# Conditioned transformer layer: two attention branches and a gated convolutional feed-forward

A Trainium2 kernel in Tile, and a series of changes to it. Each change is traced through the code, then its result is given.

The kernel streams weights through `items`: `weights` loads raw tiles on the sync queue (`LOADS` = 5), and `process` splits most of them into an F32R high part and residue, so that three matmuls stand for one fp32 product. Attention, its gates and projections come first, then a feed-forward of 44 up-projection tiles (`wui`), whose down-projection runs as products over block sums in `early_products`, in the loops over `ai`, `dci` and `ci` and, for the late items, after them. Semaphores and slots come from the framework, which tracks accesses per tile; only the sync queue is under `manual_schedule`. Most `[P, 512]` working tiles share tag `z` with `NZ` = 58 slots. The eight halves in `x1`, 16 KiB per partition, are among them: `zp` (116), `stg` (44), `u2p` (32) and `cbc` with `gt` (8) make 200 KiB, and the Trainium skill's page "SBUF — State Buffer" gives about 208 KiB as usable, so no other pool has room.

## The inputs

The reference program's inputs, by name, type and shape:

~~~text
x: float32 [1, 512, 1024]
c: float32 [1, 1024]
w_ada: float32 [1024, 6144]
b_ada: float32 [6144]
w_in: float32 [1024, 5128]
b_forget: float32 [8]
w_fox_proj: float32 [512, 1024]
w_sb_proj: float32 [512, 1024]
w_o: float32 [1024, 1024]
ln1_g: float32 [1024]
ln1_b: float32 [1024]
w_up: float32 [1024, 5632]
conv_w: float32 [3, 5632]
conv_b: float32 [5632]
w_down: float32 [2816, 1024]
ln2_g: float32 [1024]
ln2_b: float32 [1024]
~~~

## The kernel

This version passes the check below. Parts that the changes do not touch are left out, as marked.

~~~python
from contextlib import ExitStack
import concourse.bass as bass
import concourse.tile as tile
from concourse import mybir
from concourse.masks import make_identity
from concourse._compat import with_exitstack
F32 = mybir.dt.float32
F32R = mybir.dt.float32r
BF16 = mybir.dt.bfloat16
AF = mybir.ActivationFunctionType
ALU = mybir.AluOpType
AX = mybir.AxisListType
PSUM = bass.MemoryType.PSUM
P = 128
T = 512
D = 1024
KT = D // P
NB = T // P
DFF = 2816
FT = DFF // P
FP = FT // 2
H = T // 2
NH = 8
ALPHA = 2.0 ** 0.25
EPS = 1e-5
NEG = -1.0e30
W1C = 904
NG = 5
PAIRS = [(1, p) for p in range(4)] + [(0, p) for p in range(4)]
TILES = [(c, p) for p in range(1, 8) for c in "qk"]
TILES += [("sb", j) for j in range(NG, KT)] + [("fox", j) for j in range(KT)]
NZ = 58
LOADS = 5
WBUFS = 3
AHEAD = 2
NSPLIT = 3
LATE = 6
EARLY = 2
WARM = 14
CUT = 5
FILL = (15, 18, 18), (11, 11, 11)
@with_exitstack
def layer_kernel(ctx: ExitStack, tc: tile.TileContext, out, xT, x, cT, crow, wa0, wa1, bcol, bgt, w1, wct, wv, bf,
                 wp, wo, lncol, lnrow, wup, cwb, wdp):
    nc = tc.nc
    ctx.enter_context(tc.manual_schedule(engines={nc.sync.engine}))
    V, S, G, PE = nc.vector, nc.scalar, nc.gpsimd, nc.tensor
    cons = ctx.enter_context(tc.tile_pool(name="cons", bufs=1))
    t13 = [tc.dram_tile([P, 1024], F32, name=f"t13_{p}") for p in range(FP)]
    wgt = [tc.dram_tile([P, 512], F32, name=f"wgt_{q}") for q in range(LATE)]
    stg = ctx.enter_context(tc.tile_pool(name="stg", bufs=1))
    pp = ctx.enter_context(tc.tile_pool(name="pp", bufs=8, space=PSUM))
    zp = ctx.enter_context(tc.tile_pool(name="zp", bufs=1))
    st0 = ExitStack()
    early = st0.enter_context(tc.tile_pool(name="early", bufs=1))
    cnt = [0]
    def nm(s):
        cnt[0] += 1
        return f"{s}_{cnt[0]}"
    def bank():
        return pp.tile([P, 512], F32, name=nm("ps"), tag="ps")
    def paced(start, after):
        d = mybir.DependencyInfo(mybir.DependencyClass.Sync, mybir.DependencyReason.DATA)
        tc.add_manual_dep(start.ins, after.ins.name, d, reason="paced")
    def const(shape, dt, s):
        return cons.tile(shape, dt, name=s, tag=s)
    def fl(ap):
        return ap.bitcast(F32)
    def hi_of(o, i, scale=1.0):
        S.activation(o, i, AF.Copy, scale=scale)
    def lo_of(o, i, hi):
        return V.tensor_tensor(o, i, fl(hi), ALU.subtract)
    cbc = const([P, D], F32, "cbc")
    cbr = early.tile([1, 512], F32, name="cbr", tag="cbr")
# ... lines 75 to 79 left out
    warm = early.tile([P, 512], BF16, name="warm", tag="warm")
# ... lines 81 to 102 left out
    def z(dt, s, shape=(P, 512)):
        return zp.tile(list(shape), dt, name=nm(s), tag="z", bufs=NZ)
    def mm3(ps, wh, wl, ah, al, first, last):
        PE.matmul(ps, wh, ah, start=first, stop=False)
        PE.matmul(ps, wh, al, start=False, stop=False)
        return PE.matmul(ps, wl, ah, start=False, stop=last)
    items = []
    state = {"load": 0, "proc": 0}
    def add_item(src, proc, cols=1024):
        items.append([src, proc, cols, None, None])
        return len(items) - 1
    def weights(i, ahead=AHEAD):
        while state["load"] < min(len(items), i + LOADS):
            it = items[state["load"]]
            it[3] = stg.tile([P, 1024], F32, name=nm("raw"), tag="raw", bufs=LOADS)
            c = 0
            for src in it[0] if isinstance(it[0], list) else [it[0]]:
                w = src.shape[-1]
                nc.sync.dma_start(it[3][:, c : c + w], src)
                c += w
            state["load"] += 1
            while state["proc"] <= state["load"] - LOADS:
                process()
        while state["proc"] < min(len(items), i + 1 + ahead):
            process()
        return items[i][4]
    def process():
        it = items[state["proc"]]
        if state["proc"] < EARLY:
            with tc.issue_after(state["k" if state["proc"] else "after"].ins):
                it[4] = it[1](it[3])
        else:
            it[4] = it[1](it[3])
        state["proc"] += 1
    def split_proc(r, cols=1024):
        h = stg.tile([P, 1024], F32R, name=nm("wh"), tag="wh", bufs=WBUFS)
        l = stg.tile([P, 1024], F32R, name=nm("wl"), tag="wl", bufs=WBUFS)
        state["hi"] = S.activation(h[:, 0:cols], r[:, 0:cols], AF.Copy)
        lo_of(l[:, 0:cols], r[:, 0:cols], h[:, 0:cols])
        return h, l
    uh, ul, w1s, mods = [], [], [], []
    grp = [bank() for _ in range(8)]
    pend = {}
    fpad = early.tile([P, KT, P], F32R, name="fpad", tag="fpad")
    G.memset(fl(fpad), 0.0)
    PE.matmul(grp[0], ones[0:1, :], cbr, start=True, stop=True)
    S.activation(cbc[:, 512:1024], grp[0], AF.Copy)
    for n in range(WARM):
        PE.matmul(grp[5], warm[:, 0:P], warm, start=True, stop=True)
    def mod_sum(w, col, wt, c, e):
        o = modr[:, w, col, e : e + 1]
        return V.scalar_tensor_tensor(wt[:, c], wt[:, c], 1.0, cbc[:, c], ALU.mult, ALU.mult, accum_out=o)
    def mod_col(w, col, wt):
        mod_sum(w, col, wt, slice(0, D), 0)
        b, o = bcols[:, w, col : col + 1], modc[:, w, col : col + 1]
        return V.tensor_tensor(o, modr[:, w, col, 0:1], b, ALU.add)
    def first_load(j):
        wa = [early.tile([P, D], F32, name=nm("wa"), tag="wa", bufs=5) for _ in range(2)]
        r = stg.tile([P, 1024], F32, name=nm("raw"), tag="raw", bufs=LOADS)
        xt = z(F32, "xt")
        if j == 0:
# ... lines 164 to 169 left out
            nc.sync.dma_start(r[:, 384:W1C], w1[j][:, 384:W1C])
        else:
            nc.sync.dma_start(wa[0], wa0[j, 0])
            nc.sync.dma_start(r[:, 0:W1C], w1[j])
# ... lines 174 to 179 left out
    def first_acc(j):
        wa = pend[j][0]
        if j == 0:
# ... lines 183 to 188 left out
            for q in range(2):
                raw = modr[:, q, j, :]
                state["modc"] = V.scalar_tensor_tensor(modc[:, q, j : j + 1], raw[:, 0:1], raw[:, 1:2], bcols[:, q, j : j + 1], ALU.add, ALU.add)
        else:
            mod_col(0, j, wa[0])
            state["modc"] = mod_col(1, j, wa[1])
    def first_split(j):
        r = pend[j][2]
        h = stg.tile([P, 1024], F32R, name=nm("wh"), tag="wh", bufs=WBUFS)
        l = stg.tile([P, 1024], F32R, name=nm("wl"), tag="wl", bufs=WBUFS)
        hi_of(h[:, 0:W1C if j else 384], r[:, 0:W1C if j else 384])
        pend[j][2:] = [h, l, r]
    def first_pad(j):
        h, l, r = pend[j][2:]
        if j == 0:
            hi_of(h[:, 384:W1C], r[:, 384:W1C])
            c = slice(384, W1C)
            lo_of(l[:, c], r[:, c], h[:, c])
        f = slice(W1C - NH, W1C)
        hi_of(fpad[:, j, 0:NH], r[:, f])
        lo_of(fpad[:, j, 64 : 64 + NH], r[:, f], h[:, f])
    def first_mod(j):
        wa, xt = pend[j][0:2]
# ... lines 212 to 214 left out
        if j:
            h, l, r = pend[j][2:]
            with tc.issue_after(state["modc"].ins):
                state["after"] = lo_of(l[:, 0:W1C], r[:, 0:W1C], h[:, 0:W1C])
            with tc.issue_after(u.ins):
                u = state["u"] = S.activation(xt, xt, AF.Identity, bias=sh, scale=sc)
            with tc.issue_after(state["after"].ins):
                state["after"] = lo_of(b, xt, a)
        else:
            h, l, r = pend[j][2:]
            ts = V.tensor_scalar(xt, xt, sc, sh, ALU.mult, ALU.add)
            with tc.issue_after(ts.ins):
                ts = lo_of(l[:, 0:384], r[:, 0:384], h[:, 0:384])
            with tc.issue_after(ts.ins):
                state["after"] = lo_of(b, xt, a)
        with tc.issue_after(u.ins), tc.issue_after(state["after"].ins):
            first_pad(j)
        uh.append(a)
        ul.append(b)
    def first_ops(j, g):
        h, l = pend[j][2:4]
        a, b = uh[j], ul[j]
        if g == 7:
            return [(fpad[:, j, :], a), (fpad[:, j, :], b)]
        c = slice(g * P, (g + 1) * P)
        return [(h[:, c], a), (l[:, c], a), (h[:, c], b)]
    def first_mm(j, gs):
        ops = [(g, n, m) for g in gs for n, m in enumerate(first_ops(j, g))]
        if j < KT - 1:
            ops.sort(key=lambda o: o[1] + 3 * (o[0] == 7))
        for g, n, (w, u) in ops:
            PE.matmul(grp[g], w, u, start=j == 0 and n == 0, stop=j == KT - 1 and n == (1 if g == 7 else 2))
    for j in range(2):
        first_load(j)
# ... lines 249 to 251 left out
    for j in range(KT):
# ... lines 253 to 263 left out
        if j < KT - 1:
            first_mm(j, range(5, 8))
        else:
            first_mm(j, (2, 0, 1, 7, 3, 4, 5, 6))
    st0.close()
    st2 = ExitStack()
    att = st2.enter_context(tc.tile_pool(name="att", bufs=1, reuse_waits="tile"))
    OFS = ((0, 0), (2, 0), (0, 128), (1, 0))
    SEG = (((0, 128), (128, 512)), ((0, 512),), ((0, 256),))
    ptc = [[att.tile([P, 512], F32R, name=f"ptc{i}{e}", tag=f"ptc{i}{e}") for e in range(2)] for i in range(2)]
    for e in ptc:
        for t in e:
            G.memset(fl(t[:, 0:128]), 0.0)
    s2t = [att.tile([68, 512], F32R, name=f"s2_{i}", tag=f"s2_{i}") for i in range(4)]
    m2t = [att.tile([68, 512], F32R, name=f"m2_{i}", tag=f"m2_{i}") for i in range(4)]
    for t in s2t:
        G.memset(fl(t[64:68, :]), 1.0)
        G.memset(fl(t[64:66, :]), -1.0)
    for t in m2t:
        G.memset(fl(t[64:68, :]), 0.0)
    chi = att.tile([NH, 2, 512], F32R, name="chi", tag="chi")
    fq = [z(F32, "fq", (NH, 512)) for i in range(2)]
    def forget_evac():
        S.activation(fq[0], grp[7][64 : 64 + NH, :], AF.Copy)
        V.scalar_tensor_tensor(fq[1], grp[7][0:NH, :], bfs, fq[0], ALU.add, ALU.add)
    def forget(after):
        with tc.issue_after(after.ins):
            S.activation(fq[0], fq[1], AF.Abs)
            S.activation(fq[0], fq[0], AF.Exp, scale=-1.0)
            S.activation(fq[0], fq[0], AF.Ln, bias=1.0)
        V.scalar_tensor_tensor(fq[1], fq[1], 0.0, fq[0], ALU.min, ALU.subtract)
        V.tensor_tensor_scan(fq[0], ones[0:NH, 0:1].broadcast_to([NH, 512]), fq[1], 0.0, ALU.mult, ALU.add)
        hi_of(chi[:, 0, :], fq[0])
        lo_of(chi[:, 1, :], fq[0], chi[:, 0, :])
        gated.append(True)
        for h in range(4):
# ... lines 300 to 302 left out
    def decay_rows(h):
        n = slot_free(idx(0, h))
        if h < 4:
            G.memset(fl(m2t[n][64:68, :]), 1.0)
        G.dma_start(s2t[n][66:68, :], chi[h : h + 1, :, :])
        G.dma_start(m2t[n][64:66, :], chi[h : h + 1, :, :])
# ... lines 309 to 311 left out
    def slot_free(n):
        assert n < 4 or n - 4 in scored
        return n % 4
    def idx(br, h):
        return h if br == 1 else NH + h
    def q_evac(br, p, ps):
        for hh in range(2):
            h = 2 * p + hh
            r = slice(64 * hh, 64 * hh + 64)
            s1 = z(F32R, "s1")
            hi_of(s1[0:64, :], ps[r, :], 0.125)
            d = hd.setdefault((br, h), {})
            d["s1"] = s1
            if br == 0:
                s2 = s2t[slot_free(idx(br, h))]
                hi_of(s2[0:64, :], ps[r, :], 0.125)
                d["s2"] = s2
            else:
                d["s2"] = s1
        for hh in range(2):
            r = slice(64 * hh, 64 * hh + 64)
            s1 = hd[(br, 2 * p + hh)]["s1"]
            V.scalar_tensor_tensor(s1[64:128, :], ps[r, :], 0.125, fl(s1[0:64, :]), ALU.mult, ALU.subtract)
    def k_evac(br, p, ps):
        for hh in range(2):
            h = 2 * p + hh
            r = slice(64 * hh, 64 * hh + 64)
            m1 = z(F32R, "m1")
            hi_of(m1[0:64, :], ps[r, :])
            hi_of(m1[64:128, :], ps[r, :])
            d = hd.setdefault((br, h), {})
            d["m1"], d["m2"] = m1, m2t[slot_free(idx(br, h))]
        for hh in range(2):
            r = slice(64 * hh, 64 * hh + 64)
            d = hd[(br, 2 * p + hh)]
            state["k"] = lo_of(d["m2"][0:64, :], ps[r, :], d["m1"][0:64, :])
    def v_evac(br, j, half, ps):
        vv = z(F32R, "vv")
        v3 = vv.rearrange("s (p q d) -> s p q d", q=4, d=64)
        p3 = ps[:, half * 256 : (half + 1) * 256].rearrange("s (p q d) -> s p q d", q=2, d=64)
        hi_of(v3[:, :, 0::3, :], p3)
        lo_of(v3[:, :, 1:3, :], p3, v3[:, :, 0::3, :])
        vt[(br, j, half)] = vv
    def v_part(br, h, j):
        o = ((h // 2) % 2) * 256 + (h % 2) * P
        return vt[(br, j, h // 4)][:, o : o + P]
    vbk, vfi = {}, []
    def v_proc(r):
        h, l = split_proc(r)
        items[vfi[0]].append(state["hi"])
        return h, l
# ... lines 363 to 380 left out
    def proj(n, after):
        ps = bank()
        h, l = weights(n)
        for k in range(KT):
            c = slice(k * P, (k + 1) * P)
            mm3(ps, h[:, c], l[:, c], uh[k], ul[k], k == 0, k == KT - 1)
            yield 3
        after(ps)
    def stage_a(br, h):
        d = hd[(br, h)]
        bk = [bank(), bank(), bank()]
        def scores(i):
            b, o = OFS[i]
            w = max(256, (i + 1) * P)
            tb = slice(i * P, (i + 1) * P)
            PE.matmul(bk[b][:, o : o + w], d["s1"][:, tb], d["m1"][:, 0:w], start=True, stop=False)
            PE.matmul(bk[b][:, o : o + w], d["s2"][0:68, tb], d["m2"][0:68, 0:w], start=False, stop=br == 1)
        def mask(i):
            b, o = OFS[i]
            if br == 0:
                PE.matmul(bk[b][:, o + i * P : o + i * P + P], identb, mska, start=False, stop=True)
# ... lines 402 to 410 left out
        if br == 0:
            sm = att.tile([P, 12], F32, name=nm("sm"), tag="sm", bufs=3)
# ... lines 413 to 439 left out
    TRL = (((0, 0), (0, 1), (0, 2), (0, 3)), ((1, 1), (1, 2), (1, 3)), ((3, 3), (2, 2), (2, 3)))
# ... lines 441 to 459 left out
    AVL = ((0, 0, 0, 0, 512), (1, 1, 0, 128, 384), (2, 2, 256, 256, 256), (3, 2, 0, 256, 256))
# ... lines 461 to 478 left out
    def gt_tile(i):
        t = cons.tile([P, D], F32, name=f"gt{i}", tag="gt")
        nc.sync.dma_start(t, bgt[i : i + 1, :].broadcast_to([P, D]))
        return t
    gt = [None, None]
    ada_st = {}
    def ada_proc(n):
        def f(r):
            if 8 <= n < 24:
                mod_col(2 + (n - 8) // 8, n % 8, r)
                return
            g, q = n // 4, n % 4
            if q == 0:
                ada_st[g] = z(F32, "ac2")
                V.tensor_scalar_mul(ada_st[g], r[:, 0:512], cTs[:, 0:1])
            acc = ada_st[g]
            for e in range(2):
                k = 2 * q + e
                if k > 0:
                    V.scalar_tensor_tensor(acc, r[:, e * 512 : (e + 1) * 512], cTs[:, k : k + 1], acc, ALU.mult, ALU.add)
        return f
    def ada_split(g, n):
        weights(n, 0)
        acc = ada_st[g]
        ah, al = z(F32R, "ach"), z(F32R, "acl")
        hi_of(ah, acc)
        lo_of(al, acc, ah)
        ada_st[g] = ah, al
        yield 0
    def ada_sum(g):
        ah, al = ada_st.pop(g)
        ps = bank()
        i = 0 if g < 2 else 1
        if gt[i] is None:
            gt[i] = gt_tile(i)
        PE.matmul(ps, onesr, ah, start=True, stop=False)
        PE.matmul(ps, onesr, al, start=False, stop=True)
        t = gt[i][:, (g % 2) * 512 : (g % 2 + 1) * 512]
        V.scalar_tensor_tensor(t, ps, 1.0, t, ALU.add, ALU.add)
        yield 4
    sg, ma, wps = {}, {}, {}
    def gate_after(br, j):
        def f(ps):
            sg[(br, j)] = z(F32, "sg")
            S.activation(sg[(br, j)], ps, AF.Sigmoid)
        return f
    def bproj(br, j, n, after):
        ps = bank()
        h, l = weights(n)
        for q in range(4):
            c = slice(((j % 2) * 4 + q) * P, ((j % 2) * 4 + q + 1) * P)
            mm3(ps, h[:, c], l[:, c], yh[(br, q)], yl[(br, q)], q == 0, q == 3)
            yield 3
        m = sg.pop((br, j))
        V.tensor_tensor(m, ps, m, ALU.mult)
        after(m)
    woh, wol = [], []
    def wo_proc(r):
        G.tensor_tensor(r, r, gt[0], ALU.mult)
        h = [z(F32R, "woh") for _ in range(2)]
        l = [z(F32R, "wol") for _ in range(2)]
        for e in range(2):
            c = slice(e * 512, (e + 1) * 512)
            hi_of(h[e], r[:, c])
            lo_of(l[e], r[:, c], h[e])
        woh.append(h)
        wol.append(l)
    def scale_proc(q):
        def f(r):
            V.tensor_tensor(r[:, 0:512], r[:, 0:512], gt[1][:, 512:1024], ALU.mult)
            G.dma_start(wgt[q], r[:, 0:512])
        return f
    def wdc_proc(r):
        h = [z(F32R, "wdh") for _ in range(2)]
        l = [z(F32R, "wdl") for _ in range(2)]
        for e in range(2):
            c = slice(e * 512, (e + 1) * 512)
            state["last"] = S.activation(h[e], r[:, c], AF.Copy)
            lo_of(l[e], r[:, c], h[e])
        return h, l
    def split_cols(cols):
        def f(r):
            return split_proc(r, cols)
        return f
# ... lines 563 to 565 left out
    def add_ada(n=1):
        for _ in range(n):
            if skip[0]:
                skip[0] -= 1
            elif adas[0] < 24:
                add_item(wa1[adas[0]], ada_proc(adas[0]))
                adas[0] += 1
                if adas[0] in (4, 8):
                    stream.append((ada_split, (adas[0] // 4 - 1, len(items) - 1)))
                    sums.append([len(stream) + 3, adas[0] // 4 - 1])
    marks = {}
    seq = PAIRS
    def add_proj(n, after):
        stream.append((proj, (add_item(wct[TILES.index(n)], split_proc), after)))
        flush_sum(len(stream))
    def flush_sum(n):
        if sums and n >= sums[0][0]:
            stream.append((ada_sum, (sums.pop(0)[1],)))
    wpi = {}
    def add_bproj(br, j, after):
        if j % 2 == 0:
            wpi[br] = add_item(wp[br, j // 2], split_proc)
        stream.append((bproj, (br, j, wpi[br], after)))
    def add_pair(p):
        br, pr = seq[p]
        for c, ev in (("q", q_evac), ("k", k_evac)):
            if (c, p) in TILES:
                add_proj((c, p), lambda ps, ev=ev: ev(br, pr, ps))
                marks[(p, c)] = len(stream)
                add_ada(p > 1)
    def add_values(br, ada):
        for j in range(4):
            late = br == 0 and j == 2
            n = add_item(wv[br, j], v_proc if late else split_proc)
            if late:
                vfi.append(n)
            stream.append((vgroup, (br, j, n)))
            add_ada(ada)
    def add_gate(br, j):
        add_proj(("sb" if br == 1 else "fox", j), gate_after(br, j))
        add_ada()
    gb = list(range(NG, KT))
    add_pair(1)
    add_values(1, 1)
    marks["v1"] = len(stream)
    add_pair(2)
    add_gate(1, gb.pop(0))
    add_pair(3)
    add_gate(1, gb.pop(0))
    add_pair(4)
    marks["vf"] = len(stream) + 2
    add_values(0, 0)
    add_gate(1, gb.pop(0))
    add_pair(5)
    marks["y1"] = len(stream)
    bj = list(range(KT))
    for p, nb in (6, 3), (7, 5):
        add_pair(p)
# ... lines 624 to 627 left out
    def merge(j):
        def f(m):
            G.tensor_tensor(m, m, ma[j], ALU.add)
            a, b = z(F32R, "mh"), z(F32R, "ml")
            hi_of(a, m)
            lo_of(b, m, a)
            mh.append(a)
            ml.append(b)
        return f
    wos = [0]
    def add_wo():
        if wos[0] < KT:
            add_item(wo[wos[0]], wo_proc)
            wos[0] += 1
    for j in range(3):
        add_gate(0, j)
    marks["y0"] = len(stream)
    flush_sum(1 << 30)
    for j in range(KT):
# ... lines 647 to 653 left out
    while wos[0] < KT:
        add_wo()
    last_wo = len(items) - 1
    cur = {"n": 0, "g": None}
    lim = [0]
    def fill(n):
        while n > 0:
            if cur["g"] is None:
                if cur["n"] >= lim[0]:
                    return
                f, a = stream[cur["n"]]
                cur["g"] = f(*a)
            try:
                n -= next(cur["g"])
            except StopIteration:
                cur["g"] = None
                cur["n"] += 1
    def fill_to(mark):
        while cur["n"] < mark:
            fill(3)
# ... lines 674 to 689 left out
    for n, (b, h) in enumerate(heads):
        f1, f2, f3 = FILL[n // 8]
        if n + 2 < 16:
            if n == 6:
                fill_to(marks["vf"])
                forget(items[vfi[0]][5])
            if n % 2 == 0:
                fill_to(marks[(n // 2 + 1, "k")])
# ... lines 698 to 709 left out
        if n == 15:
            lim[0] = len(stream)
        fill(f3)
    fill(1 << 30)
    st2.close()
    st3 = ExitStack()
    u2p = st3.enter_context(tc.tile_pool(name="u2p", bufs=1, reuse_waits="tile"))
    u2h = u2p.tile([P, KT, 512], F32R, name="u2h", tag="u2h")
    u2l = u2p.tile([P, KT, 512], F32R, name="u2l", tag="u2l")
# ... lines 719 to 721 left out
    bm = const([P, KT], F32, "bm")
    V.scalar_tensor_tensor(gm, lnc[:, 0, :], -0.5, modc[:, 3, :], ALU.mult, ALU.mult)
    V.tensor_tensor(bm, lnc[:, 1, :], modc[:, 3, :], ALU.mult)
    V.tensor_tensor(bm, bm, modc[:, 2, :], ALU.add)
    epsc = const([P, 1], F32, "epsc")
    G.memset(epsc, EPS)
    def ln_stats(st):
        mv = cons.tile([P, 8], F32, name=nm("mv"), tag="mv", bufs=2)
        V.bn_aggr(mv[:, 0:2], st)
        v, s, y, t = mv[:, 2:3], mv[:, 3:4], mv[:, 4:5], mv[:, 5:6]
        S.activation(s, mv[:, 1:2], AF.Sqrt, bias=epsc)
        V.tensor_scalar_add(v, mv[:, 1:2], EPS)
        V.reciprocal(y, s)
        V.scalar_tensor_tensor(t, y, y, v, ALU.mult, ALU.mult)
        V.scalar_tensor_tensor(y, t, -3.0, y, ALU.add, ALU.mult)
        return mv[:, 0:1], y
    def ln_row(n):
        t = [z(F32, "lnr") for _ in range(2)]
        for e in range(2):
            nc.sync.dma_start(t[e], lnrow[n : n + 1, e * 512 : (e + 1) * 512].broadcast_to([P, 512]))
        if n % 2 == 0:
            for e in range(2):
                S.activation(t[e], t[e], AF.Copy, scale=-0.5 * ALPHA)
        else:
            for e in range(2):
                S.activation(t[e], t[e], AF.Copy, scale=ALPHA)
        return t
    cw = const([P, 2 * FT, 4], F32, "cw")
    nc.sync.dma_start(cw, cwb)
    x1 = []
# ... lines 752 to 766 left out
    def o_norm(i):
        xn, ps2 = o_st.pop(i)
        st = cons.tile([P, 2, 6], F32, name=nm("st"), tag="st", bufs=2)
        for e in range(2):
            ps = ps2[e]
            V.scalar_tensor_tensor(xn[e], xn[e], ALPHA, ps, ALU.mult, ALU.add)
            V.bn_stats(st[:, e, :], xn[e])
        mu, rs = ln_stats(st)
        for e in range(2):
            V.tensor_scalar(xn[e], xn[e], mu, rs, ALU.subtract, ALU.mult)
        x1.append(xn)
    def o_turn(i):
# ... lines 779 to 785 left out
        for q in range(4):
            c = slice(q * P, (q + 1) * P)
            S.activation(ufs[0][:, c], pts[0][:, c], AF.Identity, bias=bm[:, q : q + 1], scale=gm[:, q : q + 1])
            V.tensor_scalar(ufs[1][:, c], pts[1][:, c], gm[:, q + 4 : q + 5], bm[:, q + 4 : q + 5], ALU.mult, ALU.add)
        for e in range(2):
            uf = ufs[e].rearrange("p (a b) -> p a b", b=P)
            hi_of(u2h[:, 4 * e : 4 * e + 4, tb], uf)
            lo_of(u2l[:, 4 * e : 4 * e + 4, tb], uf, u2h[:, 4 * e : 4 * e + 4, tb])
    def o_x1(i, e):
        if not lnr:
            lnr.extend([ln_row(0), ln_row(1)])
        V.tensor_tensor(x1[i][e], x1[i][e], lnr[0][e], ALU.mult)
        V.tensor_tensor(x1[i][e], x1[i][e], lnr[1][e], ALU.add)
    def pair_proc(k):
        def f(r):
            b, d = items[k][4], [r[:, 0:512], r[:, 512:1024]]
            s = [b[:, 0:512], b[:, 512:1024]]
            V.tensor_tensor(s[0], s[0], s[1], ALU.add)
            V.tensor_tensor(s[1], s[1], d[0], ALU.add)
            V.tensor_tensor(d[0], d[0], s[0], ALU.add)
            V.tensor_tensor(d[1], d[1], d[0], ALU.add)
            w = wdc_proc(r)
            with tc.issue_after(state["last"].ins):
                S.dma_start(t13[pi.index((k, k + 1))], b)
            return w
        return f
    wui, wai, pi = [], {}, []
    def add_pair_items(p):
        k = add_item(wdp[p][:, 0:1024], lambda r: r)
        pi.append((k, add_item(wdp[p][:, 1024:2048], pair_proc(k))))
    for n in range(2 * FT):
        wui.append(add_item(wup[n], split_proc))
        if n % 4 == 3 and adas[0] < 32:
            add_item(wa1[adas[0]], ada_proc(adas[0]))
            wai[adas[0]] = len(items) - 1
            adas[0] += 1
        if n >= 6 and n % 4 == 2:
            add_pair_items((n - 6) // 4)
        if n >= 2 * FT - LATE:
            q = n - 2 * FT + LATE
            add_item(wdp[FP - LATE + q][:, 1024:1536], scale_proc(q), 512)
    ai, dci, cli, ci = [], [], [], []
    def add_late():
        if len(cli) < LATE:
            q = len(cli)
            cli.append(add_item([wgt[q], wdp[FP - LATE + q][:, 1536:2048]], wdc_proc))
    for p in range(FP):
        ai.append(add_item([wdp[p][:, 0:512], t13[p][:, 0:512]], split_proc))
        if p == 0:
            add_pair_items(FP - 1)
        if p in (3, 7):
            add_late()
    for p in range(0, FP, 2):
        ws = [t13[q][:, 512:1024] for q in range(p, min(p + 2, FP))]
        dci.append(add_item(ws, split_cols(512 * len(ws)), 512 * len(ws)))
        if p >= 2:
            add_late()
    for p in range(FP - LATE):
        ci.append(add_item(wdp[p][:, 1024:2048], split_proc))
    def up_mm(ps, h, l, ts):
        for k in range(KT):
            c = slice(k * P, (k + 1) * P)
            m = mm3(ps[:, ts], h[:, c], l[:, c], u2h[:, k, ts], u2l[:, k, ts], k == 0, k == KT - 1)
        return m
    weights(last_wo, 0)
    for ks in (range(CUT), range(CUT, KT)):
        for i in range(2):
# ... lines 853 to 855 left out
    for i in range(2, NB):
        o_mm(i, range(KT))
        o_norm(i)
        for t in ((0, 1), (2,))[i - 2]:
            o_turn(t)
    weights(wui[0], 0)
    bks = [bank() for n in range(NSPLIT)]
    for n in range(NSPLIT):
        wt = weights(wui[n], 1 if n + 1 < NSPLIT else 0)
        up_mm(bks[n], wt[0], wt[1], slice(0, 256))
        if n == NSPLIT - 2:
            o_turn(3)
    hs, ops, s4s = [], [], []
    lo, hi = slice(0, H), slice(H, T)
    top = [slice(i * P, (i + 1) * P) for i in range(2)]
    bot = [slice(H + i * P, H + (i + 1) * P) for i in range(2)]
    def blocks(e, o):
        g = z(F32, "sg1")
        if len(ops) % 2 == 0:
            s4s.append(z(F32, "sg4"))
        s4 = s4s[-1][:, lo if len(ops) % 2 == 0 else hi]
        ops.append([e, o, g, s4])
        V.tensor_tensor(g[:, lo], e[:, hi], e[:, lo], ALU.subtract)
        V.tensor_tensor(g[:, hi], o[:, lo], e[:, lo], ALU.subtract)
        V.tensor_tensor(e[:, lo], g[:, hi], e[:, hi], ALU.add)
        V.tensor_tensor(s4, o[:, hi], e[:, lo], ALU.subtract)
        yield
        fh, fo = z(F32R, "fh"), z(F32R, "fo")
        for d, t in ((lo, e), (hi, o)):
            hi_of(fh[:, d], t[:, lo])
            lo_of(fo[:, d], t[:, lo], fh[:, d])
        ops[-1] += [fh, fo]
        yield
    def product(ps, ah, al, bh, bl, first, last):
        PE.matmul(ps, ah, bh, start=first, stop=False)
        PE.matmul(ps, ah, bl, start=False, stop=False)
        return PE.matmul(ps, al, bh, start=False, stop=last)
    yz = []
    def early_products(p):
        if p == 0:
            yz.extend([[bank() for _ in range(2)] for _ in range(2)])
        h, l = weights(pi[p][1])
        fh, fo = ops[p].pop(4), ops[p].pop(4)
        for a, rows in enumerate((top, bot)):
            for i in range(2):
                product(yz[a][i], fh[:, rows[i]], fo[:, rows[i]], h[a], l[a], p == 0, p == FP - 1)
    hc = []
    for n in range(2 * FT):
        if n < NSPLIT:
            h, l = items[wui[n]][4]
            ps = bks[n]
            up_mm(ps, h, l, slice(256, 512))
        else:
            ps = bank()
            h, l = weights(wui[n], max(AHEAD, wui[min(n + 1, 2 * FT - 1)] - wui[n]))
            up_mm(ps, h, l, slice(0, 512))
            if n % 2 == 0 and 6 <= n < 22:
                o_x1((n - 6) // 4, n // 2 % 2 == 0)
            if n >= 6 and n % 4 == 2:
                early_products((n - 6) // 4)
            if n in (20, 33):
                g = 6 if n == 20 else 7
                list(ada_split(g, wai[4 * g + 3]))
            if n in (22, 34):
                list(ada_sum(6 if n == 22 else 7))
        t = z(F32, "cv")
        hc.append(t)
        S.activation(t, ps, AF.Identity, bias=cw[:, n, 3:4], scale=cw[:, n, 2:3])
        V.scalar_tensor_tensor(t[:, 1:], ps[:, 0:511], cw[:, n, 1:2], t[:, 1:], ALU.mult, ALU.add)
        V.scalar_tensor_tensor(t[:, 2:], ps[:, 0:510], cw[:, n, 0:1], t[:, 2:], ALU.mult, ALU.add)
        if n > 3:
            next(work, None)
        if n % 2 == 1:
            g, v = hc
            hc = []
            S.activation(g, g, AF.Silu)
            V.tensor_tensor(g, g, v, ALU.mult)
            hs.append(g)
            if n % 4 == 3:
                work = blocks(*hs)
                hs = []
                next(work)
    list(work)
    st3.close()
    fin = ctx.enter_context(tc.tile_pool(name="fin", bufs=1, reuse_waits="tile"))
    def fine(s):
        return fin.tile([P, 512], F32, name=nm(s), tag="fz", bufs=12)
    r = x1
    g0, g1 = gt[1][:, 0:512], gt[1][:, 512:1024]
    def half(w, e):
        return [t[:, e * 512 : (e + 1) * 512] for t in w]
    def gated(i, e, t, src, op=ALU.add):
        V.tensor_tensor(t, src, (g0, g1)[e], ALU.mult)
        V.tensor_tensor(r[i][e], r[i][e], t, op)
    def halves(a):
        t = z(F32R, "hv")
        hi_of(t[:, lo], a)
        lo_of(t[:, hi], a, t[:, lo])
        return t
    X, W = [[bank() for _ in range(2)] for _ in range(2)]
    for p in range(FP):
        e, o, g, s4 = ops[p][0:4]
        ends = p == 0, p == FP - 1
        e = ops[p][0] = halves(e[:, hi])
        gh, gl = z(F32R, "gh"), z(F32R, "gl")
        hi_of(gh, g)
        lo_of(gl, g, gh)
        ops[p][2] = gh, gl
        w = weights(ai[p])
        for i in range(2):
            product(X[i], e[:, top[i]], e[:, bot[i]], *half(w, 0), *ends)
        for i in range(2):
            m = product(W[i], gh[:, bot[i]], gl[:, bot[i]], *half(w, 1), *ends)
        if p == 0:
            early_products(FP - 1)
            y, z2 = [[fine(n) for _ in range(2)] for n in ("y", "z2")]
            for i in range(2):
                S.activation(y[i], yz[0][i], AF.Copy)
                S.activation(z2[i], yz[1][i], AF.Copy)
        if p == 5:
            lnr = []
            for i in range(2):
                t = fin.tile([P, D], F32, name=f"ln2_{i}", tag=f"ln2_{i}")
                paced(G.dma_start(t, lnrow[2 + i : 3 + i, :].broadcast_to([P, D])), m)
                lnr.append(t)
    p1, u2 = [[fine(n) for _ in range(2)] for n in ("p1", "u2")]
    def change():
        for i in range(2):
            S.activation(p1[i], X1[i], AF.Copy)
        for i in range(2):
            V.tensor_tensor(u2[i], p1[i], y[i], ALU.subtract)
            V.tensor_tensor(y[i], u2[i], W1[i], ALU.add)
    X1, W1 = X, W
    Z = [bank() for _ in range(2)]
    wc = {}
    def stat_tile():
        return cons.tile([P, 3, 6], F32, name=nm("st"), tag="st3", bufs=2)
    def tail(i, st, pieces, eng):
        tb = slice(i * P, (i + 1) * P)
        mu, rs = ln_stats(st[:, 0 : len(pieces), :])
        for e, c0, c1 in pieces:
            c = slice(e * 512 + c0, e * 512 + c1)
            v = r[i][e][:, c0:c1]
            V.scalar_tensor_tensor(v, v, mu, lnr[0][:, c], ALU.subtract, ALU.mult)
        for e, c0, c1 in pieces:
            c = slice(e * 512 + c0, e * 512 + c1)
            v = r[i][e][:, c0:c1]
            V.scalar_tensor_tensor(v, v, rs, lnr[1][:, c], ALU.mult, ALU.add)
            eng.dma_start(out[tb, c], v)
    for n, k in enumerate(dci):
        w = weights(k)
        for a in range(2):
            p = 2 * n + a
            if p < FP:
                gh, gl = ops[p][2]
                for i in range(2):
                    m = product(Z[i], gh[:, top[i]], gl[:, top[i]], *half(w, a), p == 0, p == FP - 1)
                ops[p][1:] = [halves(ops[p][1][:, hi]), halves(ops[p][3])]
        if n == 0:
            change()
        if n == 2:
            S.activation(lnr[0], lnr[0], AF.Copy, scale=-0.5)
        if n in (3, 4):
            gated(n - 1, 0, p1[n - 3], p1[n - 3])
    X, W = [[bank() for _ in range(2)] for _ in range(2)]
    c22, u3 = [[fine(n) for _ in range(2)] for n in ("c22", "u3")]
    for i in range(2):
        V.tensor_tensor(c22[i], y[i], Z[i], ALU.add)
        V.tensor_tensor(u3[i], u2[i], Z[i], ALU.add)
    for i in range(2):
        gated(i, 1, c22[i], c22[i], ALU.subtract)
        V.tensor_tensor(u3[i], u3[i], z2[i], ALU.add)
        gated(i, 0, u3[i], u3[i])
    def first_rows(i):
        st = stat_tile()
        for e in range(2):
            V.bn_stats(st[:, e, :], r[i][e])
        tail(i, st, [(0, 0, 512), (1, 0, 512)], G)
    for p in range(FP - LATE):
        o, sp = ops[p][1:3]
        w = weights(ci[p])
        for i in range(2):
            product(X[i], o[:, top[i]], o[:, bot[i]], *half(w, 1), p == 0, False)
        for i in range(2):
            product(W[i], sp[:, top[i]], sp[:, bot[i]], *half(w, 0), p == 0, p == FP - LATE - 1)
        if p % 2 == 0 and p < 4:
            first_rows(p // 2)
    for q in range(LATE):
        wc[q] = weights(cli[q])
    for i in range(2):
        V.tensor_tensor(u2[i], W[i], y[i], ALU.subtract)
        gated(2 + i, 1, u2[i], u2[i])
    for i in range(2):
        st = stat_tile()
        pieces = [(0, 0, 512), (1, 0, 512)] if i == 0 else [(0, 0, 512), (1, 0, 256), (1, 256, 512)]
        for n, (e, c0, c1) in enumerate(pieces):
            ps = bank()[:, 0 : c1 - c0] if e else X[i]
            for q in range(LATE):
                t = ops[FP - LATE + q][2 - (e == 0)]
                product(ps, t[:, top[i]], t[:, bot[i]], wc[q][0][1 - e][:, c0:c1], wc[q][1][1 - e][:, c0:c1], e == 1 and q == 0, q == LATE - 1)
            v = r[2 + i][e][:, c0:c1]
            if e:
                V.tensor_tensor(v, v, ps, ALU.add)
            else:
                gated(2 + i, 0, p1[i], ps)
            V.bn_stats(st[:, n, :], v)
        tail(2 + i, st, pieces, nc.sync)
def _pack(inputs):
    import numpy as np
    a = {k: np.ascontiguousarray(v) for k, v in inputs.items()}
    c = np.ascontiguousarray
    w_in, w_ada = a["w_in"], a["w_ada"]
# ... lines 1068 to 1080 left out
    def col(kind, n):
        if kind in ("sb", "fox"):
            return (4104 if kind == "sb" else 3080) + n * P
        br, p = PAIRS[n]
        return 1544 * br + 512 * "qkv".index(kind) + p * P
# ... lines 1086 to 1097 left out
    r["lnrow"] = c(np.stack([a["ln1_g"], a["ln1_b"], a["ln2_g"], a["ln2_b"]]))
    wu = a["w_up"].reshape(KT, P, 2, FT, P)
    r["wup"] = c(wu.transpose(3, 2, 1, 0, 4).reshape(2 * FT, P, D))
    cwb = np.concatenate([a["conv_w"], a["conv_b"][None]], axis=0).reshape(4, 2, FT, P)
    r["cwb"] = c(cwb.transpose(3, 2, 1, 0).reshape(P, 2 * FT, 4))
    wd = a["w_down"].reshape(FP, 2, P, 2, 512)
    b11, b12, b21, b22 = [wd[:, m, :, n] for m in range(2) for n in range(2)]
    r["wdp"] = c(np.concatenate([b11, b12, b22, b21], axis=2))
    return r
_NAMES = ["xT", "x", "cT", "crow", "wa0", "wa1", "bcol", "bgt", "w1", "wct", "wv", "bf", "wp", "wo", "lncol", "lnrow",
          "wup", "cwb", "wdp"]
def kernel(**inputs):
    import concourse.bacc as _bacc
# ... lines 1111 to 1115 left out
    for n in _NAMES:
        v = packed[n]
        arrays[f"in_{n}"] = v
        args.append(nc.dram_tensor(f"in_{n}", v.shape, mybir.dt.from_np(v.dtype), kind="ExternalInput").ap())
    o = nc.dram_tensor("out_0", (T, D), F32, kind="ExternalOutput").ap()
# ... lines 1121 to 1125 left out
~~~

## The check

Each version is built for the chip and then run in the instruction-level simulator with its race detector on. The run must end, and the outputs must be finite and agree with the reference within bounds. A version can fail by a data race (a PSUM bank conflict among them), a semaphore race, a deadlock, NaN or inf, wrong values, a read of memory that it has not written, or a refusal by the build. The simulator fills memory that was never written with NaN and refuses most reads of bytes that still belong to an earlier tile. Tile gives a tile its slot at its first write; tiles of one tag take their slots in the order in which the code first writes them, while other ready work may be reordered; a deadlock over slots is found when the kernel is built.

## Change 1, to the kernel above

This one passes the check and is taken as given; a later change starts from it.

~~~diff
--- before.py
+++ after.py
@@ -928,8 +928,8 @@
         if n % 2 == 1:
             g, v = hc
             hc = []
-            S.activation(g, g, AF.Silu)
-            V.tensor_tensor(g, g, v, ALU.mult)
+            S.activation(fl(g), fl(g), AF.Silu)
+            V.tensor_tensor(fl(g), fl(g), fl(v), ALU.mult)
             hs.append(g)
             if n % 4 == 3:
                 work = blocks(*hs)
~~~

## Change 2, on top of change 1

~~~diff
--- before.py
+++ after.py
@@ -833,12 +833,12 @@
         ai.append(add_item([wdp[p][:, 0:512], t13[p][:, 0:512]], split_proc))
         if p == 0:
             add_pair_items(FP - 1)
-        if p in (3, 7):
+        if p in (2, 4, 6, 8, 10):
             add_late()
     for p in range(0, FP, 2):
         ws = [t13[q][:, 512:1024] for q in range(p, min(p + 2, FP))]
         dci.append(add_item(ws, split_cols(512 * len(ws)), 512 * len(ws)))
-        if p >= 2:
+        if p == 4:
             add_late()
     for p in range(FP - LATE):
         ci.append(add_item(wdp[p][:, 1024:2048], split_proc))
@@ -870,18 +870,19 @@
     top = [slice(i * P, (i + 1) * P) for i in range(2)]
     bot = [slice(H + i * P, H + (i + 1) * P) for i in range(2)]
     def blocks(e, o):
-        g = z(F32, "sg1")
+        g = z(F32R, "sg1")
         if len(ops) % 2 == 0:
             s4s.append(z(F32, "sg4"))
         s4 = s4s[-1][:, lo if len(ops) % 2 == 0 else hi]
         ops.append([e, o, g, s4])
-        V.tensor_tensor(g[:, lo], e[:, hi], e[:, lo], ALU.subtract)
-        V.tensor_tensor(g[:, hi], o[:, lo], e[:, lo], ALU.subtract)
-        V.tensor_tensor(e[:, lo], g[:, hi], e[:, hi], ALU.add)
-        V.tensor_tensor(s4, o[:, hi], e[:, lo], ALU.subtract)
+        ef, of, gf = fl(e), fl(o), fl(g)
+        V.tensor_tensor(gf[:, lo], ef[:, hi], ef[:, lo], ALU.subtract)
+        V.tensor_tensor(gf[:, hi], of[:, lo], ef[:, lo], ALU.subtract)
+        V.tensor_tensor(ef[:, lo], gf[:, hi], ef[:, hi], ALU.add)
+        V.tensor_tensor(s4, of[:, hi], ef[:, lo], ALU.subtract)
         yield
         fh, fo = z(F32R, "fh"), z(F32R, "fo")
-        for d, t in ((lo, e), (hi, o)):
+        for d, t in ((lo, ef), (hi, of)):
             hi_of(fh[:, d], t[:, lo])
             lo_of(fo[:, d], t[:, lo], fh[:, d])
         ops[-1] += [fh, fo]
@@ -918,8 +919,8 @@
                 list(ada_split(g, wai[4 * g + 3]))
             if n in (22, 34):
                 list(ada_sum(6 if n == 22 else 7))
-        t = z(F32, "cv")
-        hc.append(t)
+        hc.append(z(F32R, "cv"))
+        t = fl(hc[-1])
         S.activation(t, ps, AF.Identity, bias=cw[:, n, 3:4], scale=cw[:, n, 2:3])
         V.scalar_tensor_tensor(t[:, 1:], ps[:, 0:511], cw[:, n, 1:2], t[:, 1:], ALU.mult, ALU.add)
         V.scalar_tensor_tensor(t[:, 2:], ps[:, 0:510], cw[:, n, 0:1], t[:, 2:], ALU.mult, ALU.add)
@@ -947,25 +948,23 @@
     def gated(i, e, t, src, op=ALU.add):
         V.tensor_tensor(t, src, (g0, g1)[e], ALU.mult)
         V.tensor_tensor(r[i][e], r[i][e], t, op)
-    def halves(a):
-        t = z(F32R, "hv")
-        hi_of(t[:, lo], a)
-        lo_of(t[:, hi], a, t[:, lo])
-        return t
+    def split_bot(t):
+        hi_of(t[:, lo], fl(t[:, hi]))
+        lo_of(t[:, hi], fl(t[:, hi]), t[:, lo])
     X, W = [[bank() for _ in range(2)] for _ in range(2)]
     for p in range(FP):
         e, o, g, s4 = ops[p][0:4]
         ends = p == 0, p == FP - 1
-        e = ops[p][0] = halves(e[:, hi])
-        gh, gl = z(F32R, "gh"), z(F32R, "gl")
-        hi_of(gh, g)
-        lo_of(gl, g, gh)
-        ops[p][2] = gh, gl
+        split_bot(e)
+        gh = z(F32R, "gh")
+        hi_of(gh, fl(g))
+        lo_of(g, fl(g), gh)
+        ops[p][2] = gh, g
         w = weights(ai[p])
         for i in range(2):
             product(X[i], e[:, top[i]], e[:, bot[i]], *half(w, 0), *ends)
         for i in range(2):
-            m = product(W[i], gh[:, bot[i]], gl[:, bot[i]], *half(w, 1), *ends)
+            m = product(W[i], gh[:, bot[i]], g[:, bot[i]], *half(w, 1), *ends)
         if p == 0:
             early_products(FP - 1)
             y, z2 = [[fine(n) for _ in range(2)] for n in ("y", "z2")]
@@ -1007,10 +1006,14 @@
         for a in range(2):
             p = 2 * n + a
             if p < FP:
-                gh, gl = ops[p][2]
+                gh, g = ops[p][2]
                 for i in range(2):
-                    m = product(Z[i], gh[:, top[i]], gl[:, top[i]], *half(w, a), p == 0, p == FP - 1)
-                ops[p][1:] = [halves(ops[p][1][:, hi]), halves(ops[p][3])]
+                    m = product(Z[i], gh[:, top[i]], g[:, top[i]], *half(w, a), p == 0, p == FP - 1)
+                split_bot(ops[p][1])
+                sp = z(F32R, "sp")
+                hi_of(sp[:, lo], ops[p][3])
+                lo_of(sp[:, hi], ops[p][3], sp[:, lo])
+                ops[p][2:] = [sp]
         if n == 0:
             change()
         if n == 2:
~~~

The change makes the `cv` and `sg1` tiles `F32R`, splits `e`, `o` and `g` in place, and puts five `add_late` items, where two stood, into the first `ai` loop. Two things are to be checked: whether each in-place split overwrites only bytes whose last reader has finished, and whether the `NZ` slots of tag `z` suffice for the `wdh` and `wdl` tiles held beside every `gh` and `g`.

`split_bot` overwrites `t[:, lo]`, then `t[:, hi]`. The last other readers of these bytes are the arithmetic of `blocks` and its `fh` and `fo` splits, all emitted by `list(work)` before the `ai` loop, and tile tracking orders each overwrite after them. `lo_of(g, fl(g), gh)` writes each element where it reads it. As to the order of reads and writes, the in-place splits hold.

`g` now stays live as the low part until the `Z` products. When `weights(ai[7])` processes the fourth late item, `z` holds 11 `o`, 11 `g`, 6 `sg4`, 8 `gh` (p = 0 to 7) and the 8 `x1` halves, for which SBUF has no other room: 44, even with every `e` released. Three late items add 12, and this one's `h[0]` and `l[0]` make 58. `h[1]`, a `wdh` tile, finds no slot.

The `gh` for p = 8 is first written behind it, so the `W` products for p = 8, 9, 10 stall, and `ai[8]`, `ai[9]`, `ai[10]` keep all three `wh` slots. `dci[0]` cannot be split, so no `Z` product releases a `gh` or `g`. `h[1]` waits on itself.

Verdict: it deadlocks.

Result: the version deadlocked.

~~~text
DeadlockException: Deadlock detected!
Tile wh_1170_6392 (needed by I-6394, InstActivation from kernel.py::140) is waiting for a slot of tag 'wh' of pool 'stg' (bufs=3); all of that tag's slots are held by wh_1149_6301, wh_1157_6333, wh_1162_6360.
[cut]
~~~

## Change 3, to the kernel above

~~~diff
--- before.py
+++ after.py
@@ -120,6 +120,8 @@
                 w = src.shape[-1]
                 nc.sync.dma_start(it[3][:, c : c + w], src)
                 c += w
+            if len(it) > 5:
+                G.dma_start(it[3], it[5], accum_op=ALU.add)
             state["load"] += 1
             while state["proc"] <= state["load"] - LOADS:
                 process()
@@ -799,10 +801,7 @@
     def pair_proc(k):
         def f(r):
             b, d = items[k][4], [r[:, 0:512], r[:, 512:1024]]
-            s = [b[:, 0:512], b[:, 512:1024]]
-            V.tensor_tensor(s[0], s[0], s[1], ALU.add)
-            V.tensor_tensor(s[1], s[1], d[0], ALU.add)
-            V.tensor_tensor(d[0], d[0], s[0], ALU.add)
+            V.tensor_tensor(d[0], d[0], b[:, 0:512], ALU.add)
             V.tensor_tensor(d[1], d[1], d[0], ALU.add)
             w = wdc_proc(r)
             with tc.issue_after(state["last"].ins):
@@ -812,6 +811,7 @@
     wui, wai, pi = [], {}, []
     def add_pair_items(p):
         k = add_item(wdp[p][:, 0:1024], lambda r: r)
+        items[k].append(wdp[p][:, 512:1536])
         pi.append((k, add_item(wdp[p][:, 1024:2048], pair_proc(k))))
     for n in range(2 * FT):
         wui.append(add_item(wup[n], split_proc))
@@ -819,10 +819,10 @@
             add_item(wa1[adas[0]], ada_proc(adas[0]))
             wai[adas[0]] = len(items) - 1
             adas[0] += 1
-        if n >= 6 and n % 4 == 2:
-            add_pair_items((n - 6) // 4)
-        if n >= 2 * FT - LATE:
-            q = n - 2 * FT + LATE
+        if n >= 5 and n % 4 == 1 and n < 2 * FT - 1:
+            add_pair_items((n - 5) // 4)
+        if 0 <= n - 2 * FT + LATE + 2 < LATE:
+            q = n - 2 * FT + LATE + 2
             add_item(wdp[FP - LATE + q][:, 1024:1536], scale_proc(q), 512)
     ai, dci, cli, ci = [], [], [], []
     def add_late():
@@ -831,7 +831,7 @@
             cli.append(add_item([wgt[q], wdp[FP - LATE + q][:, 1536:2048]], wdc_proc))
     for p in range(FP):
         ai.append(add_item([wdp[p][:, 0:512], t13[p][:, 0:512]], split_proc))
-        if p == 0:
+        if p == 1:
             add_pair_items(FP - 1)
         if p in (3, 7):
             add_late()
@@ -869,6 +869,11 @@
     lo, hi = slice(0, H), slice(H, T)
     top = [slice(i * P, (i + 1) * P) for i in range(2)]
     bot = [slice(H + i * P, H + (i + 1) * P) for i in range(2)]
+    def halves(a):
+        t = z(F32R, "hv")
+        hi_of(t[:, lo], a)
+        lo_of(t[:, hi], a, t[:, lo])
+        return t
     def blocks(e, o):
         g = z(F32, "sg1")
         if len(ops) % 2 == 0:
@@ -885,6 +890,8 @@
             hi_of(fh[:, d], t[:, lo])
             lo_of(fo[:, d], t[:, lo], fh[:, d])
         ops[-1] += [fh, fo]
+        yield
+        ops[-1][0:2] = [halves(e[:, hi]), halves(o[:, hi])]
         yield
     def product(ps, ah, al, bh, bl, first, last):
         PE.matmul(ps, ah, bh, start=first, stop=False)
@@ -907,7 +914,7 @@
             up_mm(ps, h, l, slice(256, 512))
         else:
             ps = bank()
-            h, l = weights(wui[n], max(AHEAD, wui[min(n + 1, 2 * FT - 1)] - wui[n]))
+            h, l = weights(wui[n], min(LOADS - 1, wui[min(n + 2, 2 * FT - 1)] - wui[n]))
             up_mm(ps, h, l, slice(0, 512))
             if n % 2 == 0 and 6 <= n < 22:
                 o_x1((n - 6) // 4, n // 2 % 2 == 0)
@@ -934,8 +941,8 @@
             if n % 4 == 3:
                 work = blocks(*hs)
                 hs = []
-                next(work)
-    list(work)
+                if n < 2 * FT - 1:
+                    next(work)
     st3.close()
     fin = ctx.enter_context(tc.tile_pool(name="fin", bufs=1, reuse_waits="tile"))
     def fine(s):
@@ -947,37 +954,40 @@
     def gated(i, e, t, src, op=ALU.add):
         V.tensor_tensor(t, src, (g0, g1)[e], ALU.mult)
         V.tensor_tensor(r[i][e], r[i][e], t, op)
-    def halves(a):
-        t = z(F32R, "hv")
-        hi_of(t[:, lo], a)
-        lo_of(t[:, hi], a, t[:, lo])
-        return t
     X, W = [[bank() for _ in range(2)] for _ in range(2)]
-    for p in range(FP):
-        e, o, g, s4 = ops[p][0:4]
-        ends = p == 0, p == FP - 1
-        e = ops[p][0] = halves(e[:, hi])
+    def ready(p):
+        g = ops[p][2]
         gh, gl = z(F32R, "gh"), z(F32R, "gl")
         hi_of(gh, g)
         lo_of(gl, g, gh)
         ops[p][2] = gh, gl
+    ready(0)
+    for p in range(FP):
+        ends = p == 0, p == FP - 1
+        if p:
+            ops[p - 1][3] = halves(ops[p - 1][3])
         w = weights(ai[p])
+        if p + 1 < FP:
+            ready(p + 1)
+        e, (gh, gl) = ops[p][0], ops[p][2]
         for i in range(2):
             product(X[i], e[:, top[i]], e[:, bot[i]], *half(w, 0), *ends)
         for i in range(2):
             m = product(W[i], gh[:, bot[i]], gl[:, bot[i]], *half(w, 1), *ends)
-        if p == 0:
+        next(work, None)
+        if p == 2:
             early_products(FP - 1)
             y, z2 = [[fine(n) for _ in range(2)] for n in ("y", "z2")]
             for i in range(2):
                 S.activation(y[i], yz[0][i], AF.Copy)
                 S.activation(z2[i], yz[1][i], AF.Copy)
-        if p == 5:
+        if p == 8:
             lnr = []
             for i in range(2):
                 t = fin.tile([P, D], F32, name=f"ln2_{i}", tag=f"ln2_{i}")
                 paced(G.dma_start(t, lnrow[2 + i : 3 + i, :].broadcast_to([P, D])), m)
                 lnr.append(t)
+    ops[FP - 1][3] = halves(ops[FP - 1][3])
     p1, u2 = [[fine(n) for _ in range(2)] for n in ("p1", "u2")]
     def change():
         for i in range(2):
@@ -1010,7 +1020,6 @@
                 gh, gl = ops[p][2]
                 for i in range(2):
                     m = product(Z[i], gh[:, top[i]], gl[:, top[i]], *half(w, a), p == 0, p == FP - 1)
-                ops[p][1:] = [halves(ops[p][1][:, hi]), halves(ops[p][3])]
         if n == 0:
             change()
         if n == 2:
@@ -1032,7 +1041,7 @@
             V.bn_stats(st[:, e, :], r[i][e])
         tail(i, st, [(0, 0, 512), (1, 0, 512)], G)
     for p in range(FP - LATE):
-        o, sp = ops[p][1:3]
+        o, sp = ops[p][1], ops[p][3]
         w = weights(ci[p])
         for i in range(2):
             product(X[i], o[:, top[i]], o[:, bot[i]], *half(w, 1), p == 0, False)
@@ -1051,7 +1060,7 @@
         for n, (e, c0, c1) in enumerate(pieces):
             ps = bank()[:, 0 : c1 - c0] if e else X[i]
             for q in range(LATE):
-                t = ops[FP - LATE + q][2 - (e == 0)]
+                t = ops[FP - LATE + q][3 if e else 1]
                 product(ps, t[:, top[i]], t[:, bot[i]], wc[q][0][1 - e][:, c0:c1], wc[q][1][1 - e][:, c0:c1], e == 1 and q == 0, q == LATE - 1)
             v = r[2 + i][e][:, c0:c1]
             if e:
~~~

The change forms two weight sums with an accumulating `G.dma_start`, moves the splits of `e`, `o` and `s4` earlier, and spreads the last `blocks` over the `ai` loop. Two things are to be checked: whether the accumulate into `it[3]` runs after the load lands and before `pair_proc` reads, and whether every `ops` entry is filled before its use within the `NZ` slots.

The sync load and `G.dma_start(it[3], it[5], accum_op=ALU.add)` write one tile, so tracking holds the accumulate until the load's semaphore, which the Trainium skill's page "DMA: Bandwidth & Descriptors" requires, and `pair_proc` follows both. Columns 512:1536 added onto 0:1024 give b11+b12 and b12+b22, the sums `s[0]` and `s[1]` held. `v_proc` appends to its item only when processed, after its load.

For `ops[p]`, p < 10, the third step of `blocks` runs at n = 4p+5, before the next append. `ops[10]` is appended at p = 0 of the `ai` loop, gains `fh` and `fo` at p = 1 and its halves at p = 2, ahead of `early_products(FP - 1)`; `ready(10)` runs at p = 9.

The tight `z` write is `gl` in `ready(8)`: entries 0 to 6 hold 28, entry 7 three, entry 8 four and, with their `X` products run ahead, 9 and 10 two each, `sg4` 3, `x1` 8, two late items 8, together 58. It fits. `W` for p = 8 then frees a `wh` slot for `dci[0]`, whose `Z` products release `gh` and `gl`.

Verdict: it passes the check.

Result: the version passed the check.

## Change 4, to the kernel above

~~~diff
--- before.py
+++ after.py
@@ -869,6 +869,11 @@
     lo, hi = slice(0, H), slice(H, T)
     top = [slice(i * P, (i + 1) * P) for i in range(2)]
     bot = [slice(H + i * P, H + (i + 1) * P) for i in range(2)]
+    def halves(a):
+        t = z(F32R, "hv")
+        hi_of(t[:, lo], a)
+        lo_of(t[:, hi], a, t[:, lo])
+        return t
     def blocks(e, o):
         g = z(F32, "sg1")
         if len(ops) % 2 == 0:
@@ -885,6 +890,8 @@
             hi_of(fh[:, d], t[:, lo])
             lo_of(fo[:, d], t[:, lo], fh[:, d])
         ops[-1] += [fh, fo]
+        yield
+        ops[-1][0:2] = [halves(e[:, hi]), halves(o[:, hi])]
         yield
     def product(ps, ah, al, bh, bl, first, last):
         PE.matmul(ps, ah, bh, start=first, stop=False)
~~~

The change defines `halves` earlier and adds a step to `blocks` that replaces `ops[-1][0:2]` with split tiles of `e[:, hi]` and `o[:, hi]`. Two things are to be checked: whether the later `halves(e[:, hi])` and `halves(ops[p][1][:, hi])` receive the unsplit lower halves, and whether the added `hv` tiles find slots of tag `z` in the order written.

`halves(a)` puts the F32R high part of `a` into columns `lo` and the residue into columns `hi`, by `lo_of(t[:, hi], a, t[:, lo])`. The new step of `blocks` is reached at n = 4p+5, and for the last entry inside `list(work)`, so all 11 entries have `ops[p][0]` and `ops[p][1]` replaced by such tiles before the `ai` loop starts.

That loop still runs `e = ops[p][0] = halves(e[:, hi])`. Columns `hi` of `e` are now the residue, so the left operand of `product(X[i], ...)` is a split of the residue, and the leading term is gone. `halves(ops[p][1][:, hi])` in the `dci` loop does the same to `o`, which feeds `X` in the `ci` loop and the tail. Neither call receives an unsplit half.

Slots suffice: at the last entry `z` holds 33 for the entries, 6 `sg4`, 8 `x1` halves, `fh`, `fo` and two new `hv`, 51 of 58. The run ends, and every output row takes a down-projection without its main terms: wrong values.

Verdict: it gives wrong values.

Result: the version gave wrong values.

~~~text
output 0 (1, 512, 1024): relative error 5.334e-01 (under 2e-2 is asked for); farthest at (0, 383, 209): 3.3288538455963135 for -6.945032119750977
~~~

## Change 5, on top of change 3

~~~diff
--- before.py
+++ after.py
@@ -120,8 +120,6 @@
                 w = src.shape[-1]
                 nc.sync.dma_start(it[3][:, c : c + w], src)
                 c += w
-            if len(it) > 5:
-                G.dma_start(it[3], it[5], accum_op=ALU.add)
             state["load"] += 1
             while state["proc"] <= state["load"] - LOADS:
                 process()
~~~

The change removes the accumulating `G.dma_start` from `weights` and leaves `pair_proc` and the source appended to `items[k]` as they are. Two things are to be checked: whether `b[:, 0:512]` holds the sum of two weight blocks that `pair_proc` adds to `d[0]`, and whether `t13` receives in both halves the sums that the `ai` and `dci` products need.

`_pack` lays `wdp[p]` out as b11, b12, b22, b21, 512 columns each. The item `k` loads columns 0:1024, so `b` holds b11 and b12. In the version it starts from, only the removed line read the appended source `wdp[p][:, 512:1536]` and added b12 and b22 onto them; now nothing reads that source.

`V.tensor_tensor(d[0], d[0], b[:, 0:512], ALU.add)` therefore gives b22+b11, and `d[1]` becomes b21+b22+b11. The kernel above forms b11+b12+b22 and that sum plus b21, so b12 is missing from both weight operands of `early_products`. The first place fails for all 11 pairs.

`S.dma_start(t13[...], b)` stores plain b11 and b12, where b11+b12 and b12+b22 are needed. The first half is the second operand of each `ai` item and feeds `W`; the second half feeds `Z` through `dci`. Both products are wrong, and `change()` and `c22` bring at least one of them into every output row. No wait or slot depends on the removed line, so the run ends with finite, wrong values.

Verdict: it gives wrong values.

Result: the version gave wrong values.

~~~text
output 0 (1, 512, 1024): relative error 5.678e-01 (under 2e-2 is asked for); farthest at (0, 175, 172): 9.09930419921875 for -1.847424030303955
~~~

## Change 6, on top of change 3

~~~diff
--- before.py
+++ after.py
@@ -120,8 +120,6 @@
                 w = src.shape[-1]
                 nc.sync.dma_start(it[3][:, c : c + w], src)
                 c += w
-            if len(it) > 5:
-                G.dma_start(it[3], it[5], accum_op=ALU.add)
             state["load"] += 1
             while state["proc"] <= state["load"] - LOADS:
                 process()
@@ -801,7 +799,10 @@
     def pair_proc(k):
         def f(r):
             b, d = items[k][4], [r[:, 0:512], r[:, 512:1024]]
-            V.tensor_tensor(d[0], d[0], b[:, 0:512], ALU.add)
+            s = [b[:, 0:512], b[:, 512:1024]]
+            V.tensor_tensor(s[0], s[0], s[1], ALU.add)
+            V.tensor_tensor(s[1], s[1], d[0], ALU.add)
+            V.tensor_tensor(d[0], d[0], s[0], ALU.add)
             V.tensor_tensor(d[1], d[1], d[0], ALU.add)
             w = wdc_proc(r)
             with tc.issue_after(state["last"].ins):
@@ -811,7 +812,6 @@
     wui, wai, pi = [], {}, []
     def add_pair_items(p):
         k = add_item(wdp[p][:, 0:1024], lambda r: r)
-        items[k].append(wdp[p][:, 512:1536])
         pi.append((k, add_item(wdp[p][:, 1024:2048], pair_proc(k))))
     for n in range(2 * FT):
         wui.append(add_item(wup[n], split_proc))
@@ -869,11 +869,6 @@
     lo, hi = slice(0, H), slice(H, T)
     top = [slice(i * P, (i + 1) * P) for i in range(2)]
     bot = [slice(H + i * P, H + (i + 1) * P) for i in range(2)]
-    def halves(a):
-        t = z(F32R, "hv")
-        hi_of(t[:, lo], a)
-        lo_of(t[:, hi], a, t[:, lo])
-        return t
     def blocks(e, o):
         g = z(F32, "sg1")
         if len(ops) % 2 == 0:
@@ -890,8 +885,6 @@
             hi_of(fh[:, d], t[:, lo])
             lo_of(fo[:, d], t[:, lo], fh[:, d])
         ops[-1] += [fh, fo]
-        yield
-        ops[-1][0:2] = [halves(e[:, hi]), halves(o[:, hi])]
         yield
     def product(ps, ah, al, bh, bl, first, last):
         PE.matmul(ps, ah, bh, start=first, stop=False)
@@ -954,9 +947,15 @@
     def gated(i, e, t, src, op=ALU.add):
         V.tensor_tensor(t, src, (g0, g1)[e], ALU.mult)
         V.tensor_tensor(r[i][e], r[i][e], t, op)
+    def halves(a):
+        t = z(F32R, "hv")
+        hi_of(t[:, lo], a)
+        lo_of(t[:, hi], a, t[:, lo])
+        return t
     X, W = [[bank() for _ in range(2)] for _ in range(2)]
     def ready(p):
         g = ops[p][2]
+        ops[p][0] = halves(ops[p][0][:, hi])
         gh, gl = z(F32R, "gh"), z(F32R, "gl")
         hi_of(gh, g)
         lo_of(gl, g, gh)
@@ -964,8 +963,6 @@
     ready(0)
     for p in range(FP):
         ends = p == 0, p == FP - 1
-        if p:
-            ops[p - 1][3] = halves(ops[p - 1][3])
         w = weights(ai[p])
         if p + 1 < FP:
             ready(p + 1)
@@ -987,7 +984,6 @@
                 t = fin.tile([P, D], F32, name=f"ln2_{i}", tag=f"ln2_{i}")
                 paced(G.dma_start(t, lnrow[2 + i : 3 + i, :].broadcast_to([P, D])), m)
                 lnr.append(t)
-    ops[FP - 1][3] = halves(ops[FP - 1][3])
     p1, u2 = [[fine(n) for _ in range(2)] for n in ("p1", "u2")]
     def change():
         for i in range(2):
@@ -1020,6 +1016,7 @@
                 gh, gl = ops[p][2]
                 for i in range(2):
                     m = product(Z[i], gh[:, top[i]], gl[:, top[i]], *half(w, a), p == 0, p == FP - 1)
+                ops[p][1:] = [halves(ops[p][1][:, hi]), halves(ops[p][3])]
         if n == 0:
             change()
         if n == 2:
@@ -1041,7 +1038,7 @@
             V.bn_stats(st[:, e, :], r[i][e])
         tail(i, st, [(0, 0, 512), (1, 0, 512)], G)
     for p in range(FP - LATE):
-        o, sp = ops[p][1], ops[p][3]
+        o, sp = ops[p][1:3]
         w = weights(ci[p])
         for i in range(2):
             product(X[i], o[:, top[i]], o[:, bot[i]], *half(w, 1), p == 0, False)
@@ -1060,7 +1057,7 @@
         for n, (e, c0, c1) in enumerate(pieces):
             ps = bank()[:, 0 : c1 - c0] if e else X[i]
             for q in range(LATE):
-                t = ops[FP - LATE + q][3 if e else 1]
+                t = ops[FP - LATE + q][2 - (e == 0)]
                 product(ps, t[:, top[i]], t[:, bot[i]], wc[q][0][1 - e][:, c0:c1], wc[q][1][1 - e][:, c0:c1], e == 1 and q == 0, q == LATE - 1)
             v = r[2 + i][e][:, c0:c1]
             if e:
~~~

The change restores the vector adds in `pair_proc` and the later `halves` calls, while keeping the moved pair items and the `work` steps in the `ai` loop. Two things are to be checked: whether two `next(work, None)` calls leave `fh` and `fo` ready for `early_products(FP - 1)`, and whether each `ops[p]` index holds the expected tile at `ready`, the `dci` loop and the tail.

At n = 43 `if n < 2 * FT - 1` leaves the last generator unstarted. `next(work, None)` at p = 0 appends `ops[10]` and does the subtractions, and at p = 1 adds `fh` and `fo`. `early_products(FP - 1)` stands behind that call at p = 2, so both `pop(4)` find their tiles; its weights item precedes `ai[2]`. `pair_proc` again forms b11+b12 and b12+b22 itself from columns 0:1024 and `d[0]`.

After the pops an entry is `[e, o, g, s4]`. `ready(p)` turns index 0 into `halves` of the unsplit `e[:, hi]` and index 2 into `(gh, gl)`, one iteration before use; `ready(10)` comes at p = 9. The `dci` loop unpacks index 2 before `ops[p][1:]` becomes the halves of `o` and `s4`, so `ops[p][1:3]` and `2 - (e == 0)` select them.

From p = 6 of the `ai` loop tag `z` holds 33 for the entries, 6 `sg4`, 8 `x1` halves and 8 late tiles: 55. With the previous `hv` still pending, `ready` adds `hv` (57), frees `e`, then adds `gh` and `gl`: 58, which fits. At p = 2 `fh`, `fo` and the last pair's four tiles stand beside one late item, but `early_products(FP - 1)` frees all six without a new slot. The `dci` loop and its late items are those of the kernel above.

Verdict: it passes the check.

Result: the version passed the check.

## Change 7, on top of change 3

~~~diff
--- before.py
+++ after.py
@@ -893,6 +893,8 @@
         yield
         ops[-1][0:2] = [halves(e[:, hi]), halves(o[:, hi])]
         yield
+        ops[-1][3] = halves(s4)
+        yield
     def product(ps, ah, al, bh, bl, first, last):
         PE.matmul(ps, ah, bh, start=first, stop=False)
         PE.matmul(ps, ah, bl, start=False, stop=False)
@@ -964,8 +966,6 @@
     ready(0)
     for p in range(FP):
         ends = p == 0, p == FP - 1
-        if p:
-            ops[p - 1][3] = halves(ops[p - 1][3])
         w = weights(ai[p])
         if p + 1 < FP:
             ready(p + 1)
@@ -987,7 +987,6 @@
                 t = fin.tile([P, D], F32, name=f"ln2_{i}", tag=f"ln2_{i}")
                 paced(G.dma_start(t, lnrow[2 + i : 3 + i, :].broadcast_to([P, D])), m)
                 lnr.append(t)
-    ops[FP - 1][3] = halves(ops[FP - 1][3])
     p1, u2 = [[fine(n) for _ in range(2)] for n in ("p1", "u2")]
     def change():
         for i in range(2):
~~~

The change adds a step to `blocks` that sets `ops[-1][3]` to `halves(s4)` and drops the two assignments that did so in and after the `ai` loop. Two things are to be checked: whether each generator reaches that step while `ops[-1]` is still its own entry, and whether the `NZ` slots of tag `z` suffice with these `hv` tiles live from the `wui` loop onward.

A generator starts at n = 4p+3 and is advanced once per n: `fh` and `fo` at 4p+4, the halves of `e` and `o` at 4p+5, `halves(s4)` at 4p+6. The next `ops.append` comes at 4p+7, so `ops[-1]` is still its own entry. `ops[10]` gets the step at p = 3 of the `ai` loop. That place holds.

Each entry now carries three `hv` and `g`. At p = 6, `weights(ai[6])` processes the second late item, then `ready(7)` runs. Entries 0 to 6 hold both `hv`, `gh`, `gl`: 28. Entry 7 holds two `hv`, `g` and the new `gh`: 4. Entries 8 and 9, with their `X` products run ahead, hold 6; entry 10 keeps three `hv` and `g`: 4. The `x1` halves, for which SBUF has no other room, add 8 and the late items 8: 58. `gl` for p = 7 has no slot.

`ai[7]`, `ai[8]`, `ai[9]` occupy the three `wh` slots until `W` products that need this `gl` or ones behind it. `ai[10]` and `dci[0]` cannot be split, so no `Z` product frees `gh` or `gl`: deadlock.

Verdict: it deadlocks.

Result: the version deadlocked.

~~~text
DeadlockException: Deadlock detected!
Tile wh_1192_6393 (needed by I-6395, InstActivation from kernel.py::142) is waiting for a slot of tag 'wh' of pool 'stg' (bufs=3); all of that tag's slots are held by wh_1172_6313, wh_1184_6363, wh_1190_6389.
[cut]
~~~
